# A change to a kernel

A Trainium2 kernel in raw Bass. Each change is traced through the code before it is run; then its result is given, and at the end why.

## The inputs

From the reference program:

~~~python
D_MODEL = 2048
BATCH = 1
SEQ = 256
DEPTH = 2
PLE_DIM = 256
D_FF = 4 * D_MODEL
NORM_EPS = 1e-6
ROPE_THETA = 500000.0
ROPE_FRACTION = 4
QBLK = 128
A_WIDTH = D_MODEL // 2
A_DV = 128
A_HEADS = A_WIDTH // A_DV
A_DC = A_DV // 2
A_IN = 3 * A_WIDTH
DIFF_SUBLN_EPS = 1e-5
B_WIDTH = D_MODEL // 2
B_HEAD = 64
B_HEADS = B_WIDTH // B_HEAD
DECAY_LORA = max(32, int(round(1.8 * D_MODEL ** 0.5 / 32)) * 32)
AAA_LORA = max(32, int(round(1.8 * D_MODEL ** 0.5 / 32)) * 32)
GATE_LORA = max(32, int(round(0.6 * D_MODEL ** 0.8 / 32)) * 32)
B_IN = 3 * B_WIDTH + DECAY_LORA + AAA_LORA + GATE_LORA
LNX_EPS = 64e-5
AB_IN = A_IN + B_IN
C_HEADS = 16
C_HEAD_DIM = D_MODEL // C_HEADS
C_KV_HEADS = 4
C_REP = C_HEADS // C_KV_HEADS
C_WIDTH = C_HEADS * C_HEAD_DIM
IDX_HEADS = 16
IDX_DIM = 64
TOPK_MAX = 256
LN_EPS = 1e-6
C_IN = C_WIDTH + 2 * C_KV_HEADS * C_HEAD_DIM + IDX_HEADS * IDX_DIM + IDX_DIM + IDX_HEADS
kernel_name = 'hybrid_diffattn_rwkv7_dsa_block'
~~~

The reference program's inputs, by name, type and shape:

~~~text
x: float32 [1, 256, 2048]
p: float32 [2, 1, 256, 256]
positions: int32 [1, 256]
mix_pre_g: float32 [2, 2048]
mix_post_g: float32 [2, 2048]
mlp_pre_g: float32 [2, 2048]
mlp_post_g: float32 [2, 2048]
w_mlp_up: float32 [2, 2048, 8192]
w_mlp_down: float32 [2, 8192, 2048]
w_ple_proj: float32 [2, 256, 2048]
w_ple_gate: float32 [2, 2048, 2048]
ple_post_g: float32 [2, 2048]
ab_w_in: float32 [1, 2048, 6592]
ab_w_out: float32 [1, 2048, 2048]
diff_lq1: float32 [1, 64]
diff_lk1: float32 [1, 64]
diff_lq2: float32 [1, 64]
diff_lk2: float32 [1, 64]
diff_subln_g: float32 [1, 128]
rwkv_mu: float32 [1, 3520]
rwkv_w0: float32 [1, 1024]
rwkv_w2: float32 [1, 96, 1024]
rwkv_a0: float32 [1, 1024]
rwkv_a2: float32 [1, 96, 1024]
rwkv_g2: float32 [1, 256, 1024]
rwkv_k_k: float32 [1, 1024]
rwkv_k_a: float32 [1, 1024]
rwkv_r_k: float32 [1, 16, 64]
rwkv_lnx_g: float32 [1, 1024]
rwkv_lnx_b: float32 [1, 1024]
c_w_in: float32 [1, 2048, 4176]
c_w_out: float32 [1, 2048, 2048]
idx_k_g: float32 [1, 64]
idx_k_b: float32 [1, 64]
~~~

## The kernel

This version passes the check below. Parts that the changes do not touch are left out, as marked.

~~~python
from contextlib import ExitStack, contextmanager
import math
import numpy as np
import concourse.bass as bass
from concourse import mybir
F32 = mybir.dt.float32
F32R = mybir.dt.float32r
BF16 = mybir.dt.bfloat16
I32 = mybir.dt.int32
ALU = mybir.AluOpType
ACT = mybir.ActivationFunctionType
AX = mybir.AxisListType
P = 128
T = 256
TT = T // P
D = 2048
KT = D // P
# ... lines 18 to 26 left out
C_HEADS, C_KV, C_HD = 16, 4, 128
IDX_H, IDX_D = 16, 64
C_IN = C_HEADS * C_HD + 2 * C_KV * C_HD + IDX_H * IDX_D + IDX_D + IDX_H
# ... lines 30 to 33 left out
CH = 64
NEG = -1e30
TAKEN = -3e38
W = 512
# ... lines 38 to 40 left out
def plan_slabs(plan):
    base, s = {}, 0
    for st in plan:
# ... lines 44 to 51 left out
        self.eng, self.sem, self.n, self.extra = eng, sem, 0, 0
# ... lines 53 to 63 left out
def build(nc, A, plan=FULL):
    base = plan_slabs(plan)
    ctx = ExitStack()
    sems = {}
    def sem(name):
        if name not in sems:
            sems[name] = ctx.enter_context(nc.semaphore(name))
        return sems[name]
# ... lines 72 to 78 left out
    psum = ctx.enter_context(nc.psum_tensor("psum", [P, 8 * 512], F32))
    bank = [psum[:, i * 512:(i + 1) * 512] for i in range(8)]
    h = at("h", [P, TT, D], F32, 0)
    uTh = at("uTh", [P, KT, T], F32R, 16)
    uTl = at("uTl", [P, KT, T], F32R, 32)
# ... lines 84 to 86 left out
    ident = at("ident", [P, P], F32, 112)
# ... lines 88 to 200 left out
    counts = {"m_sq": lambda st: 0 if st.endswith("_in") else 8,
# ... lines 202 to 208 left out
              "ev_ab_in": lambda st: 0, "ev_c_in": lambda st: 0,
              "h_sq": lambda st: 8 if st in GAIN else 0, "rstd": lambda st: 1 if st in GAIN else 0}
    for kind in ("xT", "xT_hi", "xT_lo"):
# ... lines 212 to 220 left out
    def mark(kind, st, v):
        before = order[:order.index(st)] if st in order else order
        return sem(kind), sum(counts[kind](a) for a in before) + v
    landed = [sem(f"landed{q}") for q in range(4)]
    hi_ready, lo_ready = sem("hi_ready"), sem("lo_ready")
    mm_used = sem("mm_used")
    def load_slab(sp, s, w, col, n, first=False):
        for q in range(4):
            if not first:
                sp.wait_ge(mm_used, 4 * s - 3 + q)
            sp.dma_start(raw[:, q, :, 0:n], w[q][:, :, bass.ds(col, n)]).then_inc(landed[q], 16)
    def split_hi(act, s, q, n=W):
        act.wait_ge(landed[q], 16 * (s + 1))
        act.activation(whi[:, q, :, 0:n], raw[:, q, :, 0:n], ACT.Copy).then_inc(hi_ready, 1)
    def split_lo(dve, s, q, n=W):
# ... lines 236 to 243 stand in the diff
                xl = lhs[1][:, 4 * q + k, tt * P:(tt + 1) * P]
                hi, lo = whi[:, q, k, 0:n], wlo[:, q, k, 0:n]
                pe.matmul(o, xh, hi, start=(q == 0 and k == 0), stop=False)
                pe.matmul(o, xh, lo, start=False, stop=False)
                last = pe.matmul(o, xl, hi, start=False, stop=(q == 3 and k == 3))
        return last
    def mm_slab(pe, s, par_, n=W, free=None, before=None, lhs=(uTh, uTl)):
        if free:
            pe.wait_ge(*free)
        for q in range(4):
            if before:
                before(q)
            pe.wait_ge(lo_ready, 4 * s + q + 1)
            mm_chunk(pe, q, par_, n, range(TT), lhs).then_inc(mm_used, 1)
    def mm_last_slab(pe, s, par_, free, before=None, lhs=(uTh, uTl)):
        pe.wait_ge(*free)
        for q in range(2):
            pe.wait_ge(lo_ready, 4 * s + q + 1)
            mm_chunk(pe, q, par_, W, range(TT), lhs).then_inc(mm_used, 1)
        if before:
            before()
        pe.wait_ge(lo_ready, 4 * s + 4)
        mm_chunk(pe, 2, par_, W, (0,), lhs)
        mm_chunk(pe, 3, par_, W, (0,), lhs).then_inc(sem("tile_mm"), 1)
        for q in (2, 3):
            mm_chunk(pe, q, par_, W, (1,), lhs).then_inc(mm_used, 1)
    def T_pe(pe, st, src, ready, b):
        for pr in range(2):
            g = 2 * b + pr
            if g >= 4:
                pe.wait_ge(*mark("xT_lo", st, g - 3))
            if g == 3 and st == order[0]:
                pe.wait_ge(sem("gpre_ready"), 1)
            for kk in range(2):
                for tt in range(TT):
                    if pr == 0 and kk == 0:
                        pe.wait_ge(*ready(tt, b))
# ... lines 281 to 283 left out
            last.then_inc(sem("xT"), 1)
    def T_act(act, st, b, gain=None):
        for pr in range(2):
            g = 2 * b + pr
            act.wait_ge(*mark("xT", st, g + 1))
# ... lines 289 to 292 left out
            last.then_inc(sem("xT_hi"), 1)
    def T_dve(dve, st, b, gain=None):
        for pr in range(2):
            g = 2 * b + pr
            dve.wait_ge(*mark("xT_hi", st, g + 1))
            for kk in range(2):
                k = 2 * g + kk
                x = bank[4 + g % 4][:, kk * T:(kk + 1) * T]
                if gain is None:
                    last = dve.tensor_tensor(uTl[:, k, :], x, uTh[:, k, :].bitcast(F32), ALU.subtract)
                else:
                    last = dve.scalar_tensor_tensor(out=uTl[:, k, :], in0=x, scalar=gpre[:, gain, k:k + 1],
                                                    in1=uTh[:, k, :].bitcast(F32), op0=ALU.mult,
                                                    op1=ALU.subtract)
            last.then_inc(sem("xT_lo"), 1)
    def pe_first(pe, st, s, par_, src, ready, n=W, free=None):
        T_pe(pe, st, src, ready, 0)
        def before(q):
            for b in (q + 1,) if q < 3 else ():
                T_pe(pe, st, src, ready, b)
            pe.wait_ge(*mark("xT_lo", st, 2 * q + 2))
        mm_slab(pe, s, par_, n, free, before)
    def act_first(act, st, s, n, gain, squares=None):
        first = st == order[0]
        for b in range(4):
            if not first and b == 0:
                split_hi(act, s, 2, n)
            T_act(act, st, b, gain)
            if first:
                split_hi(act, s, b, n)
            if squares and b:
                squares(b - 1)
            if not first and b == 1:
                split_hi(act, s, 3, n)
        if squares:
            squares(3)
    GROUPS = ((0, 0), (0, 1), (1, 0), (1, 1), (0, 2), (1, 2), (0, 3), (1, 3))
    def G_pe(pe, st, g):
        tt, b = GROUPS[g]
        if g >= 4:
            pe.wait_ge(*mark("xT_lo", st, g - 3))
# ... lines 334 to 336 left out
        last.then_inc(sem("xT"), 1)
    def G_out(eng, st, g, gain, high):
        tt, b = GROUPS[g]
        eng.wait_ge(*mark("xT" if high else "xT_hi", st, g + 1))
# ... lines 341 to 357 left out
        last.then_inc(sem("xT_hi" if high else "xT_lo"), 1)
    def pe_tiled_first(pe, st, s, par_, n, free):
        lhs = (uTh, uTl)
        def chunk(q, tiles, groups):
            pe.wait_ge(lo_ready, 4 * s + q + 1)
            pe.wait_ge(*mark("xT_lo", st, groups))
# ... lines 364 to 380 left out
        chunk(0, (1,), 3).then_inc(mm_used, 1)
        G_pe(pe, st, 4)
        G_pe(pe, st, 5)
        chunk(1, (1,), 4).then_inc(mm_used, 1)
# ... lines 385 to 388 left out
        chunk(2, range(TT), 6).then_inc(mm_used, 1)
        chunk(3, range(TT), 8).then_inc(mm_used, 1)
# ... lines 391 to 449 left out
    def tail_act(act, st, tt, early=True):
        s = base[st] + {"mlp": 31, "ple": 3}.get(st[:3], 3)
        x, mb = bank[2 * (s % 2) + tt][:], m[:, tt, 3 * W:4 * W]
# ... lines 453 to 463 left out
        if not early or tt == 0:
            if kept:
                act.activation(mb, x, ACT.Copy).then_inc(sem("m_out" if tt else "tile_out"), 1)
# ... lines 467 to 474 left out
    def tail_dve(dve, st, tt):
# ... lines 476 to 478 left out
        if st.startswith("mlp"):
            s = base[st] + 31
            dve.wait_ge(*((mm_used, 4 * s + 4) if tt else mark("tile_mm", st, 1)))
# ... lines 482 to 519 left out
    def square(act, x, total, signal, i, prev=None):
# ... lines 521 to 524 left out
        return act.activation(junk[:], x, ACT.Square, accum_out=total).then_inc(signal, 1)
# ... lines 526 to 552 left out
    def h_gain_pool(pool, st, prev):
        pool.wait_ge(*mark("gpost", prev, 16))
        for b in range(3):
# ... lines 556 to 558 left out
            for tt in range(TT):
                mb = m[:, tt, b * W:(b + 1) * W]
                pool.tensor_tensor(mb, mb, gpost[:, b * W:(b + 1) * W], ALU.mult).then_inc(sem("m_gained"), 1)
# ... lines 562 to 570 left out
    def free_of(st, i):
        if i >= 2:
            return mark(read_out[st][0], st, read_out[st][1] * (i - 1))
        if prv[st] is None:
            return None
        name, by, v = read_out[prv[st]]
        return mark(name, prv[st], by * (v + i))
# ... lines 578 to 580 left out
    def pool_setup(pool):
# ... lines 582 to 590 left out
        keep(ident[:], [[-1, P]], 1, 0, ALU.not_equal, 1.0).then_inc(sem("consts"), 1)
# ... lines 592 to 600 left out
        both = lambda x: (x[..., 0:CH], x[..., CH:P])
        pool.tensor_tensor(c_su[:], *both(m_su[:]), ALU.add).then_inc(sem("consts"), 1)
        pool.tensor_tensor(c_ui[:], *both(m_ui[:]), ALU.add).then_inc(sem("consts"), 1)
        pool.tensor_tensor(c_id[:], *both(ident[:]), ALU.add).then_inc(sem("consts"), 1)
# ... lines 605 to 625 left out
    def act_setup(act):
        act.wait_ge(sem("gpre_T"), 1)
        act.activation(gpre[:], bank[7][:, 0:4 * KT], ACT.Copy).then_inc(sem("gpre_ready"), 1)
# ... lines 629 to 631 left out
    def step(fn, eng, s, st, nn, done, n=None, mid=None, skip=False, tail=False):
# ... lines 633 to 666 left out
    def mlp_pe(pe, l, Q):
        st = f"mlp{l}"
        s = base[st] + 8 * Q
        par_ = lambda r: (base[st] + r) % 2
# ... lines 671 to 694 left out
    def mlp_act(act, l, Q):
        st = f"mlp{l}"
        first = isinstance(Q, int) and Q == 0
        final = isinstance(Q, int) and Q == 3
        for r in range(8):
            s, j, par_ = base[st] + 8 * Q + r, r % 4, (base[st] + r) % 2
            def relu():
                act.wait_ge(mm_used, 4 * s + 4)
# ... lines 703 to 718 left out
    def mlp_dve(dve, l, Q):
        st = f"mlp{l}"
        first = isinstance(Q, int) and Q == 0
        final = isinstance(Q, int) and Q == 3
        for r in range(8):
            s, j, par_ = base[st] + 8 * Q + r, r % 4, (base[st] + r) % 2
# ... lines 725 to 730 left out
            def add():
                dve.wait_ge(mm_used, 4 * s + 4)
# ... lines 733 to 746 left out
    def ple_high(act, st, k):
        if k < 2:
            act.wait_ge(*mark("ple_in", st, 32))
            act.activation(wple_hi[:, k, 0:3 * W], wple[:, k, 0:3 * W], ACT.Copy).then_inc(sem("ple_hi"), 1)
        else:
            act.wait_ge(*mark("pT_mm", st, 1))
            act.activation(pTh[:].rearrange("p k t -> p (k t)"), bank[7][:], ACT.Copy).then_inc(sem("ple_hi"), 1)
# ... lines 754 to 763 left out
        before = 2 * ((s - 1) % 2)
# ... lines 765 to 774 left out
        for tt, b in enumerate(emb_banks(j, s)):
# ... lines 776 to 784 left out
        for tt, b in enumerate(emb_banks(j, s)):
            last = act.activation(emb[:, tt, j * W:(j + 1) * W], bank[b][:], ACT.Copy)
        last.then_inc(sem("emb_out"), 1)
    def w3_high(act, st):
        act.wait_ge(*mark("ple_in", st, 48))
        for k in range(2):
            act.activation(w3_hi[k][:], w3[:, k, :], ACT.Copy).then_inc(sem("ple_hi"), 1)
# ... lines 792 to 809 left out
        for tt in range(TT):
# ... lines 811 to 813 left out
        st = f"ple{l}"
# ... lines 815 to 824 left out
    def ple_act(act, l):
        st = f"ple{l}"
        act_tiled_first(act, st, base[st], W, None)
        for j in range(4):
            s = base[st] + j
            def sigmoid():
                act.wait_ge(mm_used, 4 * s + 4)
# ... lines 832 to 839 left out
        st = f"ple{l}"
# ... lines 841 to 852 left out
    def out_keep_act(act, st, j, done):
        s = base[st] + j
        act.wait_ge(mm_used, done)
        if j == 0:
            act.wait_ge(*mark("xT", st, 8))
        for tt in range(TT):
            square(act, bank[2 * (s % 2) + tt][:], ssq[:, tt, j:j + 1], *mark("m_sq", st, 2 * j + tt + 1))
        for tt in range(TT):
            last = act.activation(m[:, tt, j * W:(j + 1) * W], bank[2 * (s % 2) + tt][:], ACT.Copy)
        last.then_inc(sem("m_out"), 1)
    def out_act(act, st):
        s = base[st]
        if st == "ab_out":
# ... lines 866 to 869 left out
            split_hi(act, s, 2)
            split_hi(act, s, 3)
            T_act(act, st, 2)
            T_act(act, st, 3)
            split_hi(act, s + 1, 0)
            split_hi(act, s + 1, 1)
            split_hi(act, s + 1, 2)
            split_hi(act, s + 1, 3)
            out_keep_act(act, st, 0, 4 * s + 6)
# ... lines 879 to 886 stand in the diff
                 mid=(lambda: ple_high(act, nxt[st], 0)) if j == 2 else None)
            if j == 2:
                ple_high(act, nxt[st], 1)
                ple_high(act, nxt[st], 2)
    def out_dve(dve, link, st):
        s = base[st]
        if st == "ab_out":
            out_norm_dve(dve, link, 0, 4)
            T_dve(dve, st, 0)
            out_norm_dve(dve, link, 1, 0)
            out_norm_dve(dve, link, 1, 1)
            T_dve(dve, st, 1)
# ... lines 899 to 901 left out
            split_lo(dve, s, 2)
            out_norm_dve(dve, link, 1, 4)
            out_norm_dve(dve, link, 1, 5)
            split_lo(dve, s, 3)
            T_dve(dve, st, 2)
            T_dve(dve, st, 3)
            for q in range(4):
# ... lines 909 to 919 stand in the diff
            if j == 2:
                ple_low(dve, nxt[st], 1)
                ple_low(dve, nxt[st], 2)
    def out_pair_pe(pe, st, src, ready):
        T_pe(pe, st, src, ready, 0)
        for v in range(2):
            for q in range(4):
                j, kc = OUT_CHUNKS[v][q]
                s = base[st] + j
                if v == 0 and q == 0:
                    T_pe(pe, st, src, ready, 1)
                if v == 0 and q == 2:
                    pe.wait_ge(sem("y_out"), 2)
                if v == 0 and q == 3:
                    T_pe(pe, st, src, ready, 2)
                    T_pe(pe, st, src, ready, 3)
                pe.wait_ge(*mark("xT_lo", st, 2 * kc + 2))
                pe.wait_ge(lo_ready, 4 * (base[st] + v) + q + 1)
                for k in range(4):
                    for tt in range(TT):
                        o = bank[2 * (s % 2) + tt][:]
                        xh = uTh[:, 4 * kc + k, tt * P:(tt + 1) * P]
                        xl = uTl[:, 4 * kc + k, tt * P:(tt + 1) * P]
                        hi, lo = whi[:, q, k, :], wlo[:, q, k, :]
                        pe.matmul(o, xh, hi, start=(kc == 0 and k == 0), stop=False)
                        pe.matmul(o, xh, lo, start=False, stop=False)
                        last = pe.matmul(o, xl, hi, start=False, stop=(kc == 3 and k == 3))
                last.then_inc(mm_used, 1)
    def out_pe(pe, st, src, ready):
        if st == "ab_out":
# ... lines 950 to 960 stand in the diff
        for w in first_waits:
            pe.wait_ge(*w)
        for g, items in enumerate(groups):
            if g >= len(banks):
                o = g - len(banks)
                pe.wait_ge(sem(f"{name}_out{o % 2}"), o // 2 + 1)
            for i, x in enumerate(items):
                rows = x.shape[1]
                last = pe.transpose(bank[banks[g % len(banks)]][0:rows, i * P:(i + 1) * P], x, ident[:])
            last.then_inc(sem(f"{name}_tr"), 1)
    def tr_out(eng, name, outs, banks, me):
        for g, (o, rows, c0, c1) in enumerate(outs):
            if g % 2 == me:
                eng.wait_ge(sem(f"{name}_tr"), g + 1)
                x = bank[banks[g % len(banks)]][0:rows, c0:c1]
                ins = eng.activation(o, x, ACT.Copy) if me == 0 else eng.tensor_copy(o, x)
# ... lines 977 to 990 left out
        for tt in range(TT):
# ... lines 992 to 1025 left out
        st, b = "ab_in", base["ab_in"]
# ... lines 1027 to 1046 left out
    def ab_in_act(act):
        st, b = "ab_in", base["ab_in"]
        act_first(act, st, b, W, GAIN[st], x_squares(act, st))
        for i, (dst, col, n) in enumerate(ab_slabs):
# ... lines 1051 to 1069 left out
            act.wait_ge(mm_used, 4 * s + 4)
# ... lines 1071 to 1076 left out
            if i == 1:
                trig_act(act)
                act.wait_ge(sem("lam_sums"), 1)
                act.activation(lam[:, 0:2], lam[:, 0:2], ACT.Exp).then_inc(sem("lam_exp"), 1)
# ... lines 1081 to 1094 left out
    def ab_in_pool(pool):
# ... lines 1096 to 1099 left out
        pool.wait_ge(*mark("xT", "ab_in", 8))
# ... lines 1101 to 1104 left out
        for i, (_, col, n) in enumerate(ab_slabs[R0:]):
# ... lines 1106 to 1114 left out
            if i == LAST:
                pool.wait_ge(mm_used, 4 * (base["ab_in"] + N_AB))
# ... lines 1117 to 1123 left out
        done, before = sem(f"shifted{slot}"), shift_at(i)[0]
# ... lines 1125 to 1132 left out
    def kk_pool(pool):
# ... lines 1134 to 1137 left out
        pool.tensor_tensor(kk0, kv.rearrange("p t (f c) -> p t f c", f=2),
                           p_kk[:].rearrange("p (f c) -> p f c", f=2).unsqueeze(1).broadcast_to([P, TT, 2, W]),
                           ALU.mult).then_inc(sem("kk"), 1)
        pool.wait_ge(sem("kk"), 1)
        pool.memset(loraT[LW:LW + 1, 0:2, :], 1.0).then_inc(sem("ones"), 1)
        pool.wait_ge(sem("ones"), 1)
        for tt in range(TT):
            if tt:
                pool.wait_ge(sem("kk_sum"), 1)
            pool.tensor_tensor(kk_sq[:].rearrange("p (f c) -> p f c", f=2), kk0[:, tt], kk0[:, tt],
                               ALU.mult).then_inc(sem("kk"), 1)
    def kk_sum_dve(dve, tt):
        dve.wait_ge(sem("kk"), 2 + tt)
# ... lines 1151 to 1157 left out
    def kk_norm_pool(pool):
        pool.wait_ge(sem("kk_norm"), 1)
        for tt in range(TT):
            for f in range(2):
                x = kk0[:, tt, f].rearrange("p (h c) -> p h c", c=BH)
                pool.tensor_tensor(x, x, nrm[:, tt, 8 * f:8 * f + 8].unsqueeze(2).broadcast_to([P, 8, BH]),
                                   ALU.mult).then_inc(sem("kk"), 1)
    def lora_weights_pool(pool):
        for dst, w, b in ((w2, "rwkv_w2", "rwkv_w0"), (a2, "rwkv_a2", "rwkv_a0")):
            pool.dma_start(dst[0:LW, :], A[w][0]).then_inc(sem("lora_in"), 16)
            pool.dma_start(dst[LW:LW + 1, :], A[b][0].unsqueeze(0)).then_inc(sem("lora_in"), 16)
        pool.dma_start(g2[:], A["rwkv_g2"][0].rearrange("(k p) n -> p k n", p=P)).then_inc(sem("g2_in"), 16)
    def lora_params_pool(pool):
        pool.wait_ge(mm_used, 4 * (base["ab_in"] + N_AB) - 3)
# ... lines 1172 to 1180 left out
        before, mu_ = shift_at(i)
# ... lines 1182 to 1195 left out
        last = rope(dve, link, x, tt, 0, HALF_A, rt)
# ... lines 1197 to 1201 left out
        st, b = "ab_in", base["ab_in"]
# ... lines 1203 to 1259 left out
    def head_transposes_act(act, hd):
        act.wait_ge(sem("qk_tr"), hd + 1)
        act.activation(qkT[:], bank[4], ACT.Copy).then_inc(sem("qkT"), 1)
# ... lines 1263 to 1267 left out
        for tt, cols, _ in PARTS3:
# ... lines 1269 to 1282 left out
        for tt, cols, _ in PARTS3:
# ... lines 1284 to 1286 left out
    def head_exp_act(act, hd):
# ... lines 1288 to 1290 left out
        for tt, cols, _ in PARTS3:
            for c in range(2):
                i = 2 * tt + c
                act.activation(pe_[:, c, cols], sm[:, c, cols], ACT.Exp, bias=mx[:, 1, i:i + 1],
                               accum_out=mx[:, 2, i:i + 1]).then_inc(sem("a_exp"), 1)
# ... lines 1296 to 1302 left out
        for tt, cols, _ in PARTS3:
# ... lines 1304 to 1319 left out
    def head_weights_act(act, hd):
        act.wait_ge(sem("a_wT_tr"), hd + 1)
        act.activation(atT[:], bank[7][:, 0:3 * P], ACT.Copy).then_inc(sem("a_wT"), 1)
    def head_values_pe(pe, hd):
        pe.wait_ge(sem("a_wT"), hd + 1)
        for tt, _, n in PARTS3:
# ... lines 1326 to 1329 left out
    def head_out_act(act, hd):
        act.wait_ge(sem("a_pv"), hd + 1)
        act.activation(za[:, :, hd * P:(hd + 1) * P], bank[5][:, 0:T], ACT.Copy).then_inc(sem("a_y"), 1)
# ... lines 1333 to 1344 left out
        for tt in range(TT):
# ... lines 1346 to 1359 left out
    def lora_out_act(act, tt):
# ... lines 1361 to 1364 left out
        act.activation(loraT[:, 2:4, t], b2[:, 2:4, :], ACT.Copy).then_inc(sem("lora_T"), 1)
# ... lines 1366 to 1374 left out
        for tt in range(TT):
# ... lines 1376 to 1380 left out
        for tt in range(TT):
# ... lines 1382 to 1404 left out
    blocks = lambda b: pair_of(b).rearrange("p (i c) -> p i c", c=CH)
# ... lines 1406 to 1416 left out
    def rwkv_pool(pool):
        pool.wait_ge(mm_used, 4 * (base["ab_in"] + N_AB))
        pool.dma_start(lnx_g[:], A["rwkv_lnx_g"][0].partition_broadcast(P)).then_inc(sem("lnx_in"), 16)
        pool.dma_start(lnx_b[:], A["rwkv_lnx_b"][0].partition_broadcast(P)).then_inc(sem("lnx_in"), 16)
        for tt in range(TT):
# ... lines 1422 to 1519 left out
        tt, h_ = c // 2, c % 2
# ... lines 1521 to 1530 left out
        tt, h_ = c // 2, c % 2
# ... lines 1532 to 1539 left out
        tt, h_ = c // 2, c % 2
# ... lines 1541 to 1558 left out
        tt, h_ = c // 2, c % 2
# ... lines 1560 to 1650 left out
    def rwkv_act(act):
# ... lines 1652 to 1654 left out
        act.activation(ex1[0][:], sums(4), ACT.Exp, scale=dec).then_inc(sem("ex"), 1)
        act.activation(ex2[0][:], sums(4), ACT.Exp, scale=-dec).then_inc(sem("ex"), 1)
        act.wait_ge(sem("cum"), 2)
        act.activation(ex1[1][:], sums(6), ACT.Exp, scale=dec).then_inc(sem("ex"), 1)
        act.wait_ge(sem("cum"), 3)
        act.activation(ex3[0][:], sums(0), ACT.Exp, scale=dec).then_inc(sem("ex"), 1)
        act.activation(ex2[1][:], sums(6), ACT.Exp, scale=-dec).then_inc(sem("ex"), 1)
        act.wait_ge(sem("cum"), 4)
        act.activation(ex3[1][:], sums(2), ACT.Exp, scale=dec).then_inc(sem("ex"), 1)
# ... lines 1664 to 1685 left out
    def x_out_of(act, tt):
        for g in range(8):
            act.wait_ge(sem("x_tr"), 8 * tt + g + 1)
            act.activation(x_outs[tt][g].rearrange("p k t -> p (k t)"), bank[XB[tt][g % len(XB[tt])]],
                           ACT.Copy).then_inc(sem("x_out"), 1)
    def gate_out(act, tt, hf, b):
        act.wait_ge(sem("rw_gm"), 2 * tt + hf + 1)
        act.activation(gv[tt][:, hf * 512:hf * 512 + 512], bank[b], ACT.Copy).then_inc(sem("rw_g"), 1)
# ... lines 1694 to 1700 left out
    def x_out_act(act, c):
        act.wait_ge(sem("x_mm"), c + 1)
        for s_ in range(2 if c == 3 else 1):
            act.activation(Xs[half(c % 2), 512 * s_:512 * s_ + 512], bank[X_BANK[c // 2] + s_][half(c % 2), :],
                           ACT.Copy).then_inc(sem(f"x_out{s_}"), 1)
    def u_out_act(act, c):
        for s_ in range(2 if c == 3 else 1):
            act.wait_ge(sem("u_mm"), 2 * c + 1 + s_)
            act.activation(Us[half(c % 2), 512 * s_:512 * s_ + 512], bank[X_BANK[c // 2] + s_][half(c % 2), :],
                           ACT.Copy).then_inc(sem(f"u_out{s_}"), 1)
    def y_out_act(act, tt):
        act.wait_ge(sem("y_mm"), tt + 1)
        act.activation(zb[:, tt, 0:BW].rearrange("p (a s c) -> p s a c", s=2, c=CH),
                       pair_of(Y_BANK).rearrange("p (s a c) -> p s a c", s=2, c=CH), ACT.Copy).then_inc(sem("y_out"), 1)
    a4 = lambda x: x[:].rearrange("p t (f c) -> p t f c", f=2)
    def rwkv_early_dve(dve, link):
        dve.wait_ge(sem("rw_sig"), 4)
        dve.wait_ge(sem("ka_rk_in"), 32)
        dve.wait_ge(sem("kk"), 7)
# ... lines 1720 to 1723 left out
    def rwkv_dve(dve, link):
        for tt in range(TT):
# ... lines 1726 to 1759 left out
        dve.tensor_reduce(bon[:], heads4(rkr[:]), AX.X, ALU.add).then_inc(sem("bon"), 1)
# ... lines 1761 to 1820 left out
    def st_dve(dve, c):
        dve.wait_ge(sem("s_mm"), c + 1)
        dve.tensor_tensor(ST[:, c % 2], bank[S_BANK[c]].rearrange("p (a c) -> p a c", c=CH),
                          WL[:, :, c:c + 1].broadcast_to([P, 8, CH]), ALU.mult).then_inc(sem("st_upd"), 1)
# ... lines 1825 to 1848 left out
    C1, C2 = C_HEADS * C_HD, C_HEADS * C_HD + C_KV * C_HD
    C3 = C2 + C_KV * C_HD
    C4 = C3 + IDX_H * IDX_D
    C5 = C4 + IDX_D
    zc = at("zc", [P, TT, C_IN], F32, 120)
    qTc = at("qTc", [P, C_HEADS, T], F32, 153)
    kTc = at("kTc", [P, C_KV, T], F32, 169)
# ... lines 1856 to 1858 left out
    mb = at("mb", [P, TT, T], F32, 184)
    rl_ = at("rl_", [P, 2, 2, T], F32, 186)
    smc = at("smc", [P, 2, 2, T], F32, 190)
    pc = at("pc", [P, 2, 2, T], F32, 194)
    pcT = at("pcT", [P, 2, 4, P], F32, 198)
    kid = at("kid", [P, TT, P], F32, 202)
    rtc = at("rtc", [P, 4, 256], F32, 203)
    mxc = at("mxc", [P, 2, 8], F32, 152.625)
    rlc = at("rlc", [P, 4, 2], F32, 152.75)
    m8 = at("m8", [P, 8], F32, 152.8125)
    ikg = at("ikg", [P, 2, IDX_D], F32, 190)
    wis = at("wis", [P, TT, IDX_H], F32, 190.5)
    ki2 = at("ki2", [P, TT, IDX_D], F32, 191)
    lns = at("lns", [P, 4], F32, 191.5)
    c_slabs = [(C3 + j * C_W, C_W) for j in range(3)] + [(C1, W)] + [(j * W, W) for j in range(4)] + [(C2, W)]
    N_C = len(c_slabs)
    T_LN, T_QI, T_UNITS, T_TOPK = 13, 18, 20, 28
# ... lines 1876 to 1881 stand in the diff
            for g in range(4):
                for j, hp in enumerate((2 * g, 2 * g + 1)):
                    for tt in range(TT):
                        last = pe.transpose(bank[4 + g][:, (2 * j + tt) * P:(2 * j + tt + 1) * P],
                                            zc[:, tt, C3 + hp * P:C3 + (hp + 1) * P], ident[:])
                last.then_inc(sem("qi_tr"), 1)
        if t == T_QI + 1:
            pe.wait_ge(sem("qi_out"), 1)
            for tt in range(TT):
                last = pe.transpose(bank[4][:, tt * P:(tt + 1) * P], kid[:, tt, :], ident[:])
            last.then_inc(sem("qi_tr"), 1)
        if T_UNITS <= t < T_UNITS + nu // 2:
            for i in (2 * (t - T_UNITS), 2 * (t - T_UNITS) + 1):
                tt, hp = c_units[i]
                nk = (tt + 1) * P
# ... lines 1897 to 1899 left out
                    pe.wait_ge(sem("i_relu"), i - 1)
                for j in range(2):
                    r = slice(64 * j, 64 * j + 64)
                    last = pe.matmul(bank[4 + 2 * (i % 2) + j][:, 0:nk], qiT[r, hp, tt * P:(tt + 1) * P], kiT[r, 0:nk],
                                     start=True, stop=True)
# ... lines 1905 to 1910 stand in the diff
                if n >= 2:
                    pe.wait_ge(sem("qc_out"), 2 * n - 2)
                col = c_slabs[i][0]
                for g in range(2):
                    for j in range(2):
                        for tt in range(TT):
                            c = col + (2 * g + j) * P
                            last = pe.transpose(bank[b + g][:, (2 * j + tt) * P:(2 * j + tt + 1) * P],
                                                zc[:, tt, c:c + P], ident[:])
                    last.then_inc(sem("qc_tr"), 1)
    def c_side_act(act, t):
        if t == T_QI:
            for g in range(4):
                act.wait_ge(sem("qi_tr"), g + 1)
                act.activation(qiT[:, 2 * g:2 * g + 2, :], bank[4 + g], ACT.Copy).then_inc(sem("qi_out"), 1)
        if t == T_QI + 1:
            act.wait_ge(sem("qi_tr"), 5)
            act.activation(kiT[:], bank[4][:, 0:T], ACT.Copy).then_inc(sem("qi_out"), 1)
        if T_UNITS <= t < T_UNITS + nu // 2:
            for i in (2 * (t - T_UNITS), 2 * (t - T_UNITS) + 1):
                tt, hp = c_units[i]
                nk = (tt + 1) * P
# ... lines 1933 to 1936 left out
                x = psum[:, b0:b0 + 1024].rearrange("p (c k) -> p c k", c=2)[:, :, 0:nk]
                act.activation(rl_[:, i % 2, :, 0:nk], x, ACT.Relu).then_inc(sem("i_relu"), 1)
        for n, (i, _, t_tr, b) in enumerate(qk_blocks):
            if t == t_tr:
                for g in range(2):
                    act.wait_ge(sem("qc_tr"), 2 * n + g + 1)
                    o = kTc[:, 2 * g:2 * g + 2, :] if n == 0 else qTc[:, 4 * (n - 1) + 2 * g:4 * (n - 1) + 2 * g + 2, :]
                    act.activation(o, bank[b + g], ACT.Copy).then_inc(sem("qc_out"), 1)
    def c_side_dve(dve, link, t):
# ... lines 1946 to 1948 left out
        if t == T_LN:
            dve.wait_ge(sem("ev_c_in"), 3)
# ... lines 1951 to 1974 left out
        for n, (i, t_rope, _, _) in enumerate(qk_blocks):
            if t == t_rope:
                dve.wait_ge(sem("ev_c_in"), i + 1)
# ... lines 1978 to 1988 left out
        if T_UNITS <= t < T_UNITS + nu // 2:
            for i in (2 * (t - T_UNITS), 2 * (t - T_UNITS) + 1):
                tt, hp = c_units[i]
                nk = (tt + 1) * P
                dve.wait_ge(sem("i_relu"), i + 1)
                for j in range(2):
                    w_, sc, y = wis[:, tt, 2 * hp + j:2 * hp + j + 1], score[:, tt, 0:nk], rl_[:, i % 2, j, 0:nk]
                    if hp + j == 0:
# ... lines 1997 to 2001 left out
        if t - T_TOPK in range(4 * TT):
            tt, part = (t - T_TOPK) // 4, (t - T_TOPK) % 4
            nk = (tt + 1) * P
            sc, ca = score[:, tt, 0:nk], causal[:, T - nk:T]
            if part == 0:
                link(dve.tensor_tensor(sc, sc, ca, ALU.add))
            for _ in range(TOPK // 32):
                link(dve.max(m8[:], sc))
                link(dve.match_replace(sc, m8[:], sc, TAKEN))
# ... lines 2011 to 2016 stand in the diff
        for i in range(1, N_C):
            mm_slab(pe, b + i, (b + i) % 2, c_slabs[i][1], (sem("ev_c_in"), i - 1) if i > 1 else free_of(st, 1),
                    lambda q: c_side_pe(pe, 4 * i + q))
    def c_in_side(fn, side, eng, st, keep):
        b = base[st]
        for i in range(N_C):
# ... lines 2023 to 2027 left out
            for q in (0, 1):
                fn(eng, s + 1, q, c_slabs[i + 1][1] if i + 1 < N_C else W)
                if q == 1 and keep:
                    keep(i)
                if i:
                    side(4 * i + q + 3)
    def c_in_act(act):
        st, b = "c_in", base["c_in"]
        act_tiled_first(act, st, b, c_slabs[0][1], GAIN[st])
# ... lines 2037 to 2042 stand in the diff
                last = act.activation(zc[:, tt, col:col + n], bank[2 * ((b + i) % 2) + tt][:, 0:n], ACT.Copy,
                                      scale=rstd_h[:, tt:tt + 1])
            last.then_inc(sem("ev_c_in"), 1)
        c_in_side(split_hi, lambda t: c_side_act(act, t), act, st, keep)
    def c_in_dve(dve, link):
        st, b = "c_in", base["c_in"]
        dve_tiled_first(dve, link, st, b, c_slabs[0][1], GAIN[st])
        dve.wait_ge(sem("trig"), 2)
        c_in_side(split_lo, lambda t: c_side_dve(dve, link, t), dve, st, None)
    def c_pool(pool):
# ... lines 2053 to 2151 stand in the diff
                              y[:, tt, b * W:(b + 1) * W])
    def y_ready(st):
        if st == "ab_out":
            return lambda tt, b: (sem("ya_done"), tt + 1) if b < 2 else (sem("yb_done"), 2 * tt + b - 1)
        return lambda tt, b: (sem("c_y"), nu)
    mats = {"ab_in": A["ab_w_in"][0], "ab_out": A["ab_w_out"][0], "c_in": A["c_w_in"][0], "c_out": A["c_w_out"][0]}
# ... lines 2158 to 2160 left out
    def _(sp):
# ... lines 2162 to 2164 left out
        for st in order:
            b = base[st]
# ... lines 2167 to 2196 left out
            else:
# ... lines 2198 to 2201 left out
                for j in range(4):
                    if st == "ab_out" and j < 2:
                        for q in range(4):
                            jj, kc = OUT_CHUNKS[j][q]
                            sp.wait_ge(mm_used, 4 * (b + j) - 3 + q)
# ... lines 2207 to 2215 left out
        for tt in range(TT):
# ... lines 2217 to 2222 left out
    def _(pool):
        pool_setup(pool)
        for st in order:
# ... lines 2226 to 2232 left out
            if not st.endswith("_in"):
                g = {"ab_out": A["mix_post_g"][0], "c_out": A["mix_post_g"][1], "mlp0": A["mlp_post_g"][0],
                     "mlp1": A["mlp_post_g"][1], "ple0": A["ple_post_g"][0], "ple1": A["ple_post_g"][1]}[st]
                pool.wait_ge(*mark("xT_lo", st, 8))
# ... lines 2237 to 2251 left out
        for st in order:
# ... lines 2253 to 2269 left out
        for tt in range(TT):
# ... lines 2271 to 2277 left out
        for st in order:
# ... lines 2279 to 2296 left out
        for tt in range(TT):
# ... lines 2298 to 2303 left out
    def _(pe):
        pe.wait_ge(sem("consts"), 1)
        pe.wait_ge(sem("gpre_in"), 32)
        pe.transpose(bank[7][:, 0:4 * KT], g_rows[:], ident[0:4 * KT, 0:4 * KT]).then_inc(sem("gpre_T"), 1)
        for st in order:
# ... lines 2309 to 2336 left out
~~~

## The check

Each version is built for the chip and then run in the instruction-level simulator with its race detector on. The run must end, and the outputs must be finite and agree with the reference within bounds. A version can fail by a data race, a semaphore race, a deadlock, NaN or inf, wrong values, a read of memory that it has not written, or a refusal by the build. The simulator fills memory that was never written with NaN and refuses most reads of bytes that still belong to an earlier tile.

## Change 1, to the kernel above

~~~diff
--- before.py
+++ after.py
@@ -236,8 +236,8 @@
         dve.wait_ge(hi_ready, 4 * s + q + 1)
         dve.tensor_tensor(wlo[:, q, :, 0:n], raw[:, q, :, 0:n], whi[:, q, :, 0:n].bitcast(F32),
                           ALU.subtract).then_inc(lo_ready, 1)
-    def mm_chunk(pe, q, par_, n, tiles, lhs):
-        for k in range(4):
+    def mm_chunk(pe, q, par_, n, tiles, lhs, blocks=range(4)):
+        for k in blocks:
             for tt in tiles:
                 o = bank[2 * par_ + tt][:, 0:n]
                 xh = lhs[0][:, 4 * q + k, tt * P:(tt + 1) * P]
@@ -879,8 +879,6 @@
             split_hi(act, s + 2, 0)
             split_hi(act, s + 2, 1)
             out_keep_act(act, st, 1, 4 * s + 8)
-        else:
-            act_first(act, st, s, W, None)
         for j in range(2 if st == "ab_out" else 0, 4):
             step(split_hi, act, s + j, st, W if j < 3 else next_width(st),
                  lambda: out_keep_act(act, st, j, 4 * (s + j) + 4), skip=(j == 0), tail=(j == 3),
@@ -909,11 +907,6 @@
                 split_lo(dve, s + 1, q)
             split_lo(dve, s + 2, 0)
             split_lo(dve, s + 2, 1)
-        else:
-            for b in range(4):
-                T_dve(dve, st, b)
-                if b >= 2:
-                    split_lo(dve, s, b)
         for j in range(2 if st == "ab_out" else 0, 4):
             step(split_lo, dve, s + j, st, W if j < 3 else next_width(st), None, skip=(j == 0), tail=(j == 3),
                  mid=(lambda: ple_low(dve, nxt[st], 0)) if j == 2 else None)
@@ -950,11 +943,9 @@
             out_pair_pe(pe, st, src, ready)
         for j in range(2 if st == "ab_out" else 0, 4):
             s = base[st] + j
-            if j == 0:
-                pe_first(pe, st, s, s % 2, src, ready, W, free_of(st, 0))
-            elif j < 3:
+            if 0 < j < 3:
                 mm_slab(pe, s, s % 2, W, free_of(st, j), lambda q: pin_pe(pe, nxt[st]) if j == 2 and q == 3 else None)
-            else:
+            elif j == 3:
                 mm_last_slab(pe, s, s % 2, free_of(st, j))
     QB = (4, 5, 6, 7)
     def tr_pe(pe, name, groups, banks, first_waits=()):
@@ -1876,6 +1867,8 @@
     qk_blocks = [(3, 17, 29, 4), (4, 21, 30, 6), (5, 25, 32, 4), (6, 29, 33, 6), (7, 33, 35, 4)]
     c_units = [(tt, hp) for tt in range(TT) for hp in range(8)]
     nu = len(c_units)
+    a_units = [(tt, 2 * b + p_) for b in range(4) for tt in range(TT) for p_ in range(2)]
+    SC_BANK, PT_BANK, PV_BANK, ZT_BANK = (6, 7), (4, 5), 2, (3, 3, 3, 3, 3, 3, 4, 5)
     def c_side_pe(pe, t):
         if t == T_QI:
             pe.wait_ge(sem("qi_roped"), 1)
@@ -1905,6 +1898,10 @@
                 last.then_inc(sem("i_mm"), 1)
         for n, (i, _, t_tr, b) in enumerate(qk_blocks):
             if t == t_tr:
+                if n == 4:
+                    pe.wait_ge(sem("qc_out"), 2 * n)
+                    c_scores_pe(pe, 0)
+                    c_scores_pe(pe, 1)
                 pe.wait_ge(sem("qc_roped"), n + 1)
                 if n == 0:
                     pe.wait_ge(sem("i_relu"), nu)
@@ -2011,6 +2008,9 @@
             if part == 3:
                 link(dve.tensor_scalar(mb[:, tt, 0:nk], sc, TAKEN / 2, NEG, ALU.is_gt, ALU.mult))
                 link(dve.tensor_tensor(mb[:, tt, 0:nk], mb[:, tt, 0:nk], ca, ALU.add))
+                if tt == 1:
+                    c_mask_dve(dve, 0)
+                    c_mask_dve(dve, 1)
     def c_in_pe(pe):
         st, b = "c_in", base["c_in"]
         pe_tiled_first(pe, st, b, b % 2, c_slabs[0][1], free_of(st, 0))
@@ -2037,6 +2037,9 @@
         def keep(i):
             if i == 0:
                 act.wait_ge(*mark("rstd", st, 1))
+            if i == N_C - 1:
+                c_exp_act(act, 0)
+                c_exp_act(act, 1)
             act.wait_ge(mm_used, 4 * (b + i) + 4)
             col, n = c_slabs[i]
             for tt in range(TT):
@@ -2053,99 +2056,171 @@
         pool.wait_ge(sem("ev_c_in"), 1)
         for i, n in enumerate(("idx_k_g", "idx_k_b")):
             pool.dma_start(ikg[:, i, :], A[n][0].partition_broadcast(P)).then_inc(sem("ikg_in"), 16)
+    def unit(u):
+        tt, hp = a_units[u]
+        return tt, hp, (tt + 1) * P
+    def c_scores_pe(pe, u):
+        tt, hp, nk = unit(u)
+        if u >= 2:
+            pe.wait_ge(sem("c_masked"), u - 1)
+        for j in range(2):
+            last = pe.matmul(bank[SC_BANK[u % 2]][:, j * nk:(j + 1) * nk], qTc[:, 2 * hp + j, tt * P:(tt + 1) * P],
+                             kTc[:, hp // 2, 0:nk], start=True, stop=True)
+        last.then_inc(sem("c_scores"), 1)
+    def c_weights_pe(pe, u):
+        tt, hp, nk = unit(u)
+        pe.wait_ge(sem("c_exp"), 2 * u + 2)
+        if u >= 2:
+            pe.wait_ge(sem("c_wT"), u - 1)
+        for j in range(2):
+            for kb in range(tt + 1):
+                q = j * (tt + 1) + kb
+                last = pe.transpose(bank[PT_BANK[u % 2]][:, q * P:(q + 1) * P], pc[:, u % 2, j, kb * P:(kb + 1) * P],
+                                    ident[:])
+        last.then_inc(sem("c_tr"), 1)
+    def c_values_pe(pe, u):
+        tt, hp, nk = unit(u)
+        pe.wait_ge(sem("c_wT"), u + 1)
+        if u >= 2:
+            pe.wait_ge(sem("c_y"), u - 1)
+        for j in range(2):
+            c = (2 * (u % 2) + j) * P
+            for kb in range(tt + 1):
+                last = pe.matmul(bank[PV_BANK][:, c:c + P], pcT[:, u % 2, j * (tt + 1) + kb, :],
+                                 zc[:, kb, C2 + (hp // 2) * P:C2 + (hp // 2 + 1) * P],
+                                 start=(kb == 0), stop=(kb == tt))
+        last.then_inc(sem("c_pv"), 1)
+    def c_turn_pe(pe, g):
+        st = "c_out"
+        pe.wait_ge(sem("c_y"), 4 * (g // 2) + 4)
+        if 0 < g < 6:
+            pe.wait_ge(*mark("xT_lo", st, g))
+        if g == 6:
+            pe.wait_ge(sem("c_wT"), nu)
+        for kk in range(2):
+            for tt in range(TT):
+                c = (2 * g + kk) * P
+                last = pe.transpose(bank[ZT_BANK[g]][:, (2 * kk + tt) * P:(2 * kk + tt + 1) * P], zc[:, tt, c:c + P],
+                                    ident[:])
+        last.then_inc(sem("xT"), 1)
+    def c_turn_high(act, g):
+        st = "c_out"
+        act.wait_ge(*mark("xT", st, g + 1))
+        act.activation(uTh[:, 2 * g:2 * g + 2, :], bank[ZT_BANK[g]].rearrange("p (k t) -> p k t", k=2),
+                       ACT.Copy).then_inc(sem("xT_hi"), 1)
+    def c_turn_low(dve, g):
+        st = "c_out"
+        dve.wait_ge(*mark("xT_hi", st, g + 1))
+        dve.tensor_tensor(uTl[:, 2 * g:2 * g + 2, :], bank[ZT_BANK[g]].rearrange("p (k t) -> p k t", k=2),
+                          uTh[:, 2 * g:2 * g + 2, :].bitcast(F32), ALU.subtract).then_inc(sem("xT_lo"), 1)
+    def c_out_blocks(pe, q, blocks):
+        st, s = "c_out", base["c_out"]
+        if q == 0 and blocks[0] == 0:
+            pe.wait_ge(*free_of(st, 0))
+        if blocks[0] == 0:
+            pe.wait_ge(lo_ready, 4 * s + q + 1)
+            pe.wait_ge(*mark("xT_lo", st, 2 * q + 2))
+        last = mm_chunk(pe, q, s % 2, W, range(TT), (uTh, uTl), blocks)
+        if blocks[-1] == 3:
+            last.then_inc(mm_used, 1)
+    TURNS = {8: 0, 9: 1, 12: 2, 13: 3, 16: 4, 17: 5}
     def c_pe(pe):
         pe.wait_ge(sem("qc_out"), 2 * len(qk_blocks))
-        pe.wait_ge(sem("ev_c_in"), N_C)
-        for i in range(nu + 3):
+        for i in range(2, nu + 3):
             if i < nu:
-                tt, hp = c_units[i]
-                nk = (tt + 1) * P
-                if i >= 2:
-                    pe.wait_ge(sem("c_masked"), i - 1)
-                for j in range(2):
-                    last = pe.matmul(bank[2 * (i % 2) + j][:, 0:nk], qTc[:, 2 * hp + j, tt * P:(tt + 1) * P],
-                                     kTc[:, hp // 2, 0:nk], start=True, stop=True)
-                last.then_inc(sem("c_scores"), 1)
-            if 0 <= i - 2 < nu:
-                u = i - 2
-                tt, hp = c_units[u]
-                pe.wait_ge(sem("c_exp"), 2 * u + 2)
-                if u >= 2:
-                    pe.wait_ge(sem("c_wT"), u - 1)
-                for j in range(2):
-                    for kb in range(tt + 1):
-                        q = j * (tt + 1) + kb
-                        last = pe.transpose(bank[4 + u % 2][:, q * P:(q + 1) * P], pc[:, u % 2, j, kb * P:(kb + 1) * P],
-                                            ident[:])
-                last.then_inc(sem("c_tr"), 1)
+                c_scores_pe(pe, i)
+            if i == 2:
+                c_weights_pe(pe, 0)
+                pe.wait_ge(sem("ev_c_in"), N_C)
+            if 1 <= i - 2 < nu:
+                c_weights_pe(pe, i - 2)
+            if 0 <= i - 3 < nu:
+                c_values_pe(pe, i - 3)
+            if i in TURNS:
+                c_turn_pe(pe, TURNS[i])
+            if i >= 12 and i - 12 < 7:
+                c_out_blocks(pe, (i - 12) // 4, range((i - 12) % 4, (i - 12) % 4 + 1))
+        c_out_blocks(pe, 1, range(3, 4))
+        c_out_blocks(pe, 2, range(0, 2))
+        c_turn_pe(pe, 6)
+        c_turn_pe(pe, 7)
+        c_out_blocks(pe, 2, range(2, 4))
+        c_out_blocks(pe, 3, range(4))
+    def c_exp_act(act, i):
+        tt, hp, nk = unit(i)
+        act.wait_ge(sem("c_max"), i + 1)
+        if i >= 2:
+            act.wait_ge(sem("c_tr"), i - 1)
+        for j in range(2):
+            act.activation(pc[:, i % 2, j, 0:nk], smc[:, i % 2, j, 0:nk], ACT.Exp, bias=mxc[:, i % 2, 2 + j:3 + j],
+                           accum_out=mxc[:, i % 2, 4 + j:5 + j]).then_inc(sem("c_exp"), 1)
+    def c_act(act):
+        s = base["c_out"]
+        for i in range(2, nu + 3):
+            if i < nu:
+                c_exp_act(act, i)
             if 0 <= i - 3 < nu:
                 u = i - 3
-                tt, hp = c_units[u]
-                pe.wait_ge(sem("c_wT"), u + 1)
-                if u >= 2:
-                    pe.wait_ge(sem("c_y"), u - 1)
-                for j in range(2):
-                    for kb in range(tt + 1):
-                        last = pe.matmul(bank[6 + u % 2][:, j * P:(j + 1) * P], pcT[:, u % 2, j * (tt + 1) + kb, :],
-                                         zc[:, kb, C2 + (hp // 2) * P:C2 + (hp // 2 + 1) * P],
-                                         start=(kb == 0), stop=(kb == tt))
-                last.then_inc(sem("c_pv"), 1)
-    def c_act(act):
-        for i in range(nu + 3):
-            if i < nu:
-                tt, hp = c_units[i]
-                nk = (tt + 1) * P
-                act.wait_ge(sem("c_max"), i + 1)
-                if i >= 2:
-                    act.wait_ge(sem("c_tr"), i - 1)
-                for j in range(2):
-                    act.activation(pc[:, i % 2, j, 0:nk], smc[:, i % 2, j, 0:nk], ACT.Exp,
-                                   bias=mxc[:, i % 2, 2 + j:3 + j],
-                                   accum_out=mxc[:, i % 2, 4 + j:5 + j]).then_inc(sem("c_exp"), 1)
-            if 0 <= i - 3 < nu:
-                u = i - 3
-                tt, hp = c_units[u]
+                tt, hp, nk = unit(u)
                 act.wait_ge(sem("c_pv"), u + 1)
                 act.wait_ge(sem("c_rl"), u + 1)
                 for j in range(2):
-                    hd = 2 * hp + j
-                    last = act.activation(zc[:, tt, hd * P:(hd + 1) * P], bank[6 + u % 2][:, j * P:(j + 1) * P],
+                    hd, c = 2 * hp + j, (2 * (u % 2) + j) * P
+                    last = act.activation(zc[:, tt, hd * P:(hd + 1) * P], bank[PV_BANK][:, c:c + P],
                                           ACT.Copy, scale=rlc[:, u % 4, j:j + 1])
                 last.then_inc(sem("c_y"), 1)
+            if i - 1 in TURNS:
+                c_turn_high(act, TURNS[i - 1])
+            if i in (11, 15):
+                split_hi(act, s, {11: 2, 15: 3}[i])
+        c_turn_high(act, 6)
+        c_turn_high(act, 7)
+    def c_mask_dve(dve, i):
+        tt, hp, nk = unit(i)
+        dve.wait_ge(sem("c_scores"), i + 1)
+        if i >= 2:
+            dve.wait_ge(sem("c_exp"), 2 * (i - 1))
+        x = bank[SC_BANK[i % 2]][:, 0:2 * nk].rearrange("p (c k) -> p c k", c=2)
+        y = smc[:, i % 2, :, 0:nk]
+        dve.scalar_tensor_tensor(out=y, in0=x, scalar=C_HD ** -0.5,
+                                 in1=mb[:, tt, 0:nk].unsqueeze(1).broadcast_to([P, 2, nk]), op0=ALU.mult,
+                                 op1=ALU.add).then_inc(sem("c_masked"), 1)
+        if i >= 2:
+            c_copy_dve(dve, i - 2)
+        dve.wait_ge(sem("c_masked"), i + 1)
+        dve.tensor_reduce(mxc[:, i % 2, 0:2], y, AX.X, ALU.max).then_inc(sem("c_top"), 1)
+        if i >= 2:
+            c_recip_dve(dve, i - 2)
+        dve.wait_ge(sem("c_top"), i + 1)
+        if i >= 2:
+            dve.wait_ge(sem("c_rl"), i - 1)
+        dve.tensor_scalar(mxc[:, i % 2, 2:4], mxc[:, i % 2, 0:2], -1.0, None, ALU.mult).then_inc(sem("c_max"), 1)
+    def c_copy_dve(dve, u):
+        nq = 2 * (a_units[u][0] + 1)
+        dve.wait_ge(sem("c_tr"), u + 1)
+        if u >= 2:
+            dve.wait_ge(sem("c_pv"), u - 1)
+        dve.tensor_copy(pcT[:, u % 2, 0:nq, :], bank[PT_BANK[u % 2]][:, 0:nq * P]).then_inc(sem("c_wT"), 1)
+    def c_recip_dve(dve, u):
+        dve.wait_ge(sem("c_exp"), 2 * u + 2)
+        if u >= 4:
+            dve.wait_ge(sem("c_y"), u - 3)
+        dve.reciprocal(rlc[:, u % 4, :], mxc[:, u % 2, 4:6]).then_inc(sem("c_rl"), 1)
     def c_dve(dve, link):
-        for i in range(nu + 2):
+        s = base["c_out"]
+        for i in range(2, nu + 3):
             if i < nu:
-                tt, hp = c_units[i]
-                nk = (tt + 1) * P
-                dve.wait_ge(sem("c_scores"), i + 1)
-                if i >= 2:
-                    dve.wait_ge(sem("c_exp"), 2 * (i - 1))
-                x = psum[:, 1024 * (i % 2):1024 * (i % 2) + 1024].rearrange("p (c k) -> p c k", c=2)[:, :, 0:nk]
-                y = smc[:, i % 2, :, 0:nk]
-                dve.scalar_tensor_tensor(out=y, in0=x, scalar=C_HD ** -0.5,
-                                         in1=mb[:, tt, 0:nk].unsqueeze(1).broadcast_to([P, 2, nk]), op0=ALU.mult,
-                                         op1=ALU.add).then_inc(sem("c_masked"), 1)
-            if i >= 2:
-                u = i - 2
-                nq = 2 * (c_units[u][0] + 1)
-                dve.wait_ge(sem("c_tr"), u + 1)
-                if u >= 2:
-                    dve.wait_ge(sem("c_pv"), u - 1)
-                dve.tensor_copy(pcT[:, u % 2, 0:nq, :], bank[4 + u % 2][:, 0:nq * P]).then_inc(sem("c_wT"), 1)
-            if i < nu:
-                dve.wait_ge(sem("c_masked"), i + 1)
-                dve.tensor_reduce(mxc[:, i % 2, 0:2], y, AX.X, ALU.max).then_inc(sem("c_top"), 1)
-            if i >= 2:
-                dve.wait_ge(sem("c_exp"), 2 * u + 2)
-                if u >= 4:
-                    dve.wait_ge(sem("c_y"), u - 3)
-                dve.reciprocal(rlc[:, u % 4, :], mxc[:, u % 2, 4:6]).then_inc(sem("c_rl"), 1)
-            if i < nu:
-                dve.wait_ge(sem("c_top"), i + 1)
-                if i >= 2:
-                    dve.wait_ge(sem("c_rl"), i - 1)
-                dve.tensor_scalar(mxc[:, i % 2, 2:4], mxc[:, i % 2, 0:2], -1.0, None,
-                                  ALU.mult).then_inc(sem("c_max"), 1)
+                c_mask_dve(dve, i)
+            elif i - 2 < nu:
+                c_copy_dve(dve, i - 2)
+                c_recip_dve(dve, i - 2)
+            if i - 2 in TURNS:
+                c_turn_low(dve, TURNS[i - 2])
+            if i in (12, 16):
+                split_lo(dve, s, {12: 2, 16: 3}[i])
+        c_turn_low(dve, 5)
+        c_turn_low(dve, 6)
+        c_turn_low(dve, 7)
     def y_src(st):
         y = za if st == "ab_out" else zc
         return lambda tt, b: (zb[:, tt, (b - 2) * W:(b - 1) * W] if st == "ab_out" and b >= 2 else
~~~

### Trace

1. Hunks in order, with no judgement.
- `mm_chunk` gains `blocks=range(4)`.
- `out_act`, `out_dve` and `out_pe` drop the c_out first-slab branch: `act_first`, `T_dve` with `split_lo` q=2,3, and `pe_first`.
- New tables `a_units`, `SC_BANK` (6,7), `PT_BANK` (4,5), `PV_BANK` 2, `ZT_BANK` (3 six times, then 4, 5).
- `c_side_pe` issues scores 0 and 1 at t=35. `c_side_dve` masks them at its part 3, tt=1. `keep(8)` runs their exps.
- `c_pe`, `c_act` and `c_dve` start at i=2 and interleave c_out's turns, its splits for q=2,3 and its slab 0 matmuls. Semaphores: c_scores, c_masked, c_top, c_max, c_exp, c_tr, c_wT, c_pv, c_rl, c_y, xT, xT_hi, xT_lo, mm_used.

2. Default of `blocks`. Old callers pass six arguments and get `range(4)`. `start=(q == 0 and k == 0)` still fires once per tile, and `stop` at q=3, k=3. In `c_out_blocks`, single-block ranges run k=0..3 in order, and `mm_used` increments only when `blocks[-1] == 3`, four times over the slab. This count agrees with the removed `mm_slab`.

3. Early scores. At t=35, n=4, PE waits `qc_out` 8, so ACT has finished copying block n=3 out of banks 6 and 7. Units 0 and 1 are (0,0) and (0,1). They read qTc heads 0..3, filled by n=1, and kTc head 0, filled by n=0. The inputs exist before the read.

4. Early masks. Could DVE stop at `c_scores` 1 with PE waiting on DVE? PE's scores need `qc_out` 8, from ACT at t=33, which needs `qc_tr` 8 and `qc_roped` 4, roped at t=29. PE's next wait, `qc_roped` 5, is produced by DVE at t_rope=33, before 35. That chain has no cycle. smc at 190..194 KiB overlays ikg, wis, ki2 and lns; wis is last used by the index units, t=20..27, ahead of t=35. mb[:, 0] is written at t=31.

5. Early exps. `keep(8)` waits `c_max` 1 and 2, which follow from the masks. The mask of unit 0 or 1 has no wait on exps because i < 2. pc at 194..198 and mxc at 152.625 KiB (zc ends at exactly 120 + 33408/1024 = 152.625) are free of the printed live tensors.

6. Replaced c_out splits. q=0,1 of slab 0 come from `c_in_side` at i=8, where `s + 1` is c_out's first slab. `c_act` adds q=2 at i=11 and q=3 at i=15; `c_dve` adds them at 12 and 16. The middle of `step` is left out, but its `skip=(j == 0)` argument is unchanged. xT, xT_hi and xT_lo still have eight increments each for c_out.

7. Bank 2. `c_values_pe(u)` waits `c_y` u-1, which covers unit u-2, while ACT may still read unit u-1 from the other columns of bank 2. For u=3, PE needs `c_wT` 4 and `c_y` 2; ACT reads unit 2 after `c_pv` 3. Does another wait order this read first? `c_weights_pe(4)` needs exp(4), which ACT issues before y(2), so it does not. The Trainium skill's PSUM page says that a TensorE write and a ScalarE read of one bank and quadrant at the same time collide even on disjoint columns. This is a possible conflict, dependent on timing.

8. Turns on PE, first trips. TURNS = {8:0, 9:1, 12:2, 13:3, 16:4, 17:5}.
- PE i=8: scores(8), weights(6), values(5), then turn 0. It waits `c_y` 4. Units 0..3 cover heads 0..3 in both tt; values(3) was issued at i=6, so this is met. xT reaches 1 (relative to the mark).
- PE i=9: scores(9), so `c_scores` is 10. weights(7), values(6), then turn 1. It waits `c_y` 4, then, because `0 < g < 6`, `mark("xT_lo", st, g)` with g=1.

9. Who gives xT_lo its first c_out increment? Only `c_turn_low(dve, 0)`, since the `T_dve` path was removed for c_out. `c_dve` calls it under `if i - 2 in TURNS`, so at DVE i=10. In that trip the order is `c_mask_dve(dve, 10)` first, whose opening line is `dve.wait_ge(sem("c_scores"), i + 1)`, that is 11.

10. Count of `c_scores` while PE stands in turn 1: units 0 and 1 from t=35 and units 2..9 from `c_pe`, ten in all. The eleventh comes from `c_scores_pe(pe, 10)` at PE i=10, after turn 1 in PE's program order. PE waits for xT_lo 1, DVE for `c_scores` 11, and each increment lies behind the other's wait.

11. Can ACT break this cycle? `c_turn_high(act, 0)` runs at ACT i=9, needs only xT 1, and raises xT_hi. It touches neither `c_scores` nor xT_lo. Could DVE reach the low part earlier? At i=9, i-2=7 is not in TURNS. The mark's base is the sum over earlier stages, which c_out cannot have exceeded by then. The cycle holds on every schedule. The pair i=12, 13 has the same shape: turn 3 wants xT_lo 3, given at DVE i=14 after `c_scores` 15, with only 14 issued.

12. Remaining places. Turn 6 waits `c_y` 16 and `c_wT` 16, so banks 4 and 5 and zc heads are settled there. Slab 1's banks follow xT_lo 8. Neither adds an earlier stop. Slab 0's parity depends on plan bases that are left out; banks 2 and 3 fit only if it is even, so nothing is claimed there.

13. Weighing. The bank 2 overlap can come earlier in time but depends on timing and on how the detector treats disjoint columns. The PE and DVE cycle at turn 1 is certain whatever the timing. The forecast is a hang in the c phase, with PE at the xT_lo wait of turn 1 and DVE at the `c_scores` wait of unit 10.

Verdict before the run: it deadlocks (chance of passing: 3 in 100).

### Result

The version failed with a data race.

~~~text
PsumBankConflict: PSUM bank conflict (core 0): Activation READ(psum) and the earlier PE WRITE(psum) both use PSUM bank 2, partitions 0-31, and nothing orders them: the earlier instruction is PE instruction #7847 and engine Activation is only synchronized with PE instructions through #7839.
Prior Instruction I-15158 :  PE Matmult out=[dt.float32@psum_set+1408:[[4096, 128], [1, 128]]] in=[dt.float32@zc_163_set+2560:[[8352, 128], [1, 128]], dt.float32@pcT_173_set+640:[[1024, 128], [1, 128]]] start_tensor_calc=True stop_tensor_calc=True tile_size=(128, 128) tile_position=(0, 0)  update:S[c_pv]++1
Current Instruction I-2805 : ACT Activation wait:S[c_rl]>=1 out=[dt.float32@zc_163_set:[[8352, 128], [1, 128]]] in=[dt.float32@psum_set+1024:[[4096, 128], [1, 128]], 0, dt.float32@rlc_177_set:[[8, 128], [1, 1]], 0] func=ActivationFunctionType.Copy 
~~~

## Trying a fix

Step 7 names it: offset 1408 is unit 1's second head, 1024 unit 0's first, both bank 2; `u >= 2` skips `c_y` for unit 1. Each unit must wait for the previous unit's readout. Steps 9 to 11's deadlock also needs turns two trips apart.

~~~diff
--- before.py
+++ after.py
@@ -2082,6 +2082,6 @@
         tt, hp, nk = unit(u)
         pe.wait_ge(sem("c_wT"), u + 1)
-        if u >= 2:
-            pe.wait_ge(sem("c_y"), u - 1)
+        if u >= 1:
+            pe.wait_ge(sem("c_y"), u)
         for j in range(2):
             c = (2 * (u % 2) + j) * P
@@ -2124,5 +2124,5 @@
         if blocks[-1] == 3:
             last.then_inc(mm_used, 1)
-    TURNS = {8: 0, 9: 1, 12: 2, 13: 3, 16: 4, 17: 5}
+    TURNS = {7: 0, 9: 1, 11: 2, 13: 3, 15: 4, 17: 5}
     def c_pe(pe):
         pe.wait_ge(sem("qc_out"), 2 * len(qk_blocks))
~~~

Values(u) at PE trip u+3 waits for ACT's trip u+2, whose scores and transposes PE already issued, so the wait closes no cycle. Each low turn follows scores issued before the next turn; `c_y` 4, 8 and 12 come at ACT trips 6, 10 and 14, early enough. Turn 5 stays at 17, so the loop ends still match. The remaining risk is slab 0's parity, likely even, or a fault hidden in left-out lines. Chance of passing: 85 in 100.

The patched version passed the check.

The run confirms that the two hunks together pass; it was not made on a chip. The patch cures the overlap in bank 2 and gives up running unit u's values matmuls beside ACT's readout of unit u-1. The `c_y` hunk was not run without the `TURNS` hunk, so the deadlock rests on the code. That deadlock does not call for moving turn 4: with turns 4 and 5 at 16 and 17, the low part of turn 4 falls at DVE i=18, where no wait for new scores stands before it. That slab 0's parity is "likely even" was a guess at left-out plan bases.

## Why change 1 failed

The deciding rule is on the Trainium skill's PSUM page: accesses of two engines are to be ordered by bank × quadrant, disjoint columns included. Before the change `bank[6 + u % 2]` put neighbouring units in different banks, so `c_y` u-1 covered the last reader of the bank about to be written.

A chip would be exposed too: by that page an overlap in time raises `PSUM_COLLISION` and mostly gives the reader wrong data. Whether these two overlap there is not run.

The trace in hindsight. The forecast was wrong in step 13, which called the bank 2 overlap something that "depends on timing and on how the detector treats disjoint columns" and put the hang first. Both doubts were closable: step 7 had cited the page's disjoint-column rule, and a detector of missing order needs no actual overlap. Step 7 also took u=3 as its example and missed u=1, where no `c_y` wait exists at all. That pair meets at PE i=4 against ACT i=3, well before the turn at i=9, so the printed loops already rank the race first.

Steps 9 to 11 recount correctly, and turn 3 has the same shape. By the code that is a real second fault, but no run showed it, as the race stopped the first one. The patched version lacks it: with turns 0 and 1 at PE i=7 and 9, the low part of turn 0 falls at DVE i=9 and needs `c_scores` 10, issued in PE's trip 9 before turn 1. Turns 2 and 3 at i=11 and 13 follow the same pattern.

To carry over. When alternating PSUM buffers are merged from two banks into column halves of one, recheck the reuse order: some chain of waits must put the immediately preceding unit's read by another engine before the new write, starting with unit 1. An unordered pair met early in the loops outranks a deadlock that lies several trips later.
